# A change to a kernel

A Trainium2 kernel in raw Bass. Each change is traced through the code before it is run; then its result is given, and at the end why.

## The inputs

From the reference program:

~~~python
D_MODEL = 1024
BATCH = 1
SEQ = 512
DEPTH = 1
CHUNK = 64
ROPE_THETA = 10000.0
RMS_EPS = 1e-6
NEG_INF = -1e30
A_HEADS = 8
A_HEAD_DIM = 64
A_WIDTH = A_HEADS * A_HEAD_DIM
IDX_HEADS = 8
IDX_DIM = 64
IDX_ROPE_DIM = 32
TOPK_MAX = 256
SPARSE_Q_BLOCK = 32
B_HEADS = 8
B_NOPE_DIM = 64
B_ROPE_DIM = 32
B_QK_DIM = B_NOPE_DIM + B_ROPE_DIM
B_V_DIM = 64
B_WIDTH = B_HEADS * B_V_DIM
Q_LORA = 384
KV_LORA = 256
DENSE_Q_BLOCK = 128
D_MIX = A_WIDTH + B_WIDTH
IN_SPLITS = (A_WIDTH, A_WIDTH, A_WIDTH, A_WIDTH, IDX_HEADS * IDX_DIM, IDX_DIM, IDX_HEADS,
             Q_LORA, KV_LORA, B_ROPE_DIM, B_WIDTH)
D_IN = 4 * A_WIDTH + IDX_HEADS * IDX_DIM + IDX_DIM + IDX_HEADS + Q_LORA + KV_LORA + B_ROPE_DIM + B_WIDTH
DEPTH_2 = 4
N_MIXERS = 3
BLOCK = 128
N_BUCKETS = 32
MAX_DISTANCE = 128
N_BIAS_CH = 16
DA_HEADS = 8
DA_QK_DIM = 64
DA_V_DIM = 2 * DA_QK_DIM
SB_HEADS = 16
SB_DIM = D_MODEL // SB_HEADS
SW_Q_HEADS = 16
SW_KV_HEADS = 4
SW_DIM = 64
SW_WINDOW = 128
D_FF = 2752
def setup_inputs(seed=0):
    out = dict(first_inputs(seed))
    for name, value in second_inputs(seed + 1).items():
        if name != "x":
            out[name + "_2"] = value
    return out
def setup_inputs(seed=0):
    import zlib
    import numpy as np
    out = dict(_drawn_inputs(seed))
    spreads = {}
    factors = {'norm_gain': 3.956,
     'a_q_norm': 8.0,
     'a_k_norm': 8.0,
     'b_q_latent_norm': 8.0,
     'b_kv_latent_norm': 8.0,
     'b_q_norm': 8.0,
     'b_k_norm': 8.0,
     'sw_sinks_2': 64.0,
     'rel_bias_2': 2.798,
     'attn_norm_2': 8.0,
     'ffn_norm_2': 8.0,
     'da_lambda_2': 8.0,
     'da_subln_2': 8.0,
     'sw_w_qkv_2': 5.435,
     'ffn_conv_b_2': 8.0}
    for name, (base, spread) in spreads.items():
        noise = np.random.default_rng([zlib.crc32(name.encode()), seed]).standard_normal(out[name].shape)
        drawn = base * np.exp(spread * noise) if base else spread * noise
        out[name] = __import__('jax').numpy.asarray(drawn.astype(out[name].dtype))
    for name, factor in factors.items():
        out[name] = (out[name] * factor).astype(out[name].dtype)
    return out
~~~

## The kernel

This version passes the check below. Parts that the changes do not touch are left out, as marked.

~~~python
from contextlib import ExitStack
from itertools import chain as joined
import math
import numpy as np
import concourse.bass as bass
from concourse import mybir
F32 = mybir.dt.float32
F32R = mybir.dt.float32r
ALU = mybir.AluOpType
ACT = mybir.ActivationFunctionType
AX = mybir.AxisListType
P = 128
S = 512
# ... lines 14 to 33 left out
N_CH = 16
SLOTS = 3
LAST_DOWN = f"down{N_LAYERS - 1}"
TOKENS = (slice(0, S // 2), slice(S // 2, S))
RESULT = (slice(0, 4), slice(4, 6), slice(6, 8))
TOEP = 640
# ... lines 40 to 49 left out
MIXER = ("diff", "stick", "window", "diff")
# ... lines 51 to 71 left out
    def at(self, name, k):
        return self.base.get(name, 0) + k
# ... lines 74 to 78 left out
PAIRS_B = B_HEADS // 2
# ... lines 80 to 99 left out
TURNS_AFTER = (1, 0, 0, 0, 0, 0, 0, 0)
PAIRS_AFTER = (0, 1, 2, 2, 2, 2, 2, 1)
def some_after(table, unit, first=0):
    done = first + sum(table[:unit])
    return range(done, done + table[unit])
ROOTS = {"q_latent": (0, 0, TT), "q_b": (1, 0, 32), "kv_latent": (2, 32, TT), "k_b": (3, 32, 32),
         "k_a": (4, 0, 32), "q_a": (5, 32, 32)}
TILES = KT
QK_V = ("qk", "qk", "v") * 4
# ... lines 109 to 115 stand in the diff
WINDOW_V_UNIT = 5
HI_AT = {"diff": {3: (0, 1), 4: (1, 0), 5: (1, 2), 6: (2, 1), 7: (3, 0), 8: (3, 2), 9: (4, 1), 10: (5, 0),
                  11: (5, 2), 12: (6, 1), 13: (7, 0), 14: (8, 0)}}
HI_AT["stick"] = {**HI_AT["diff"], 14: (8, 1)}
HI_AT["window"] = {4: (0, 1), 5: (1, 2), 6: (4, 0), 7: (6, 0), 8: (7, 2)}
def plan_stages():
    def residual(parts):
        return {"piece": 4 * parts, "unit_ready": 8, "unit_taken": 8, "part_used": 4 * (parts - 1),
                "sq_ready": KT, "sq_added": KT - 1, "xh_ready": KT, "xl_ready": KT}
# ... lines 125 to 129 left out
    def mix(mixer):
        n = len(PIECES_OF[mixer])
        t = {"piece": n, "pu_ready": 2 * n, "pu_taken": 2 * n, "su_ready": 8 * TILES, "su_taken": 8 * TILES,
             "r_turned": 1, "rtok_ready": 1, "pv_done": TILES, "oh_ready": TILES, "ol_ready": TILES}
        heads = TILES if mixer == "diff" else 2 * TILES
        t.update({"turned": heads, "at_ready": heads})
        if mixer == "diff":
            t.update(exped=64, rl_ready=8, c1_ready=8, e1_scaled=32, normed=32, o_taken=8, osq_ready=8, osum_done=8,
                     ov_ready=8, oln_ready=8, ors_ready=8, on_ready=8)
# ... lines 139 to 144 stand in the diff
    rtok = {"r_turned": 1, "rtok_ready": 1}
    plan = [("first", {"xh_ready": KT, "xl_ready": KT, "sq_ready": KT, "sq_added": KT - 1}),
            ("norm_in", norm),
            ("index_q", linear(3, 8, **rtok)),
            ("latents_q", linear(1, 2)),
            ("expand_q", linear(2, UQ_UNITS)),
            ("latents_kv", linear(1, 2)),
            ("expand_kv", linear(1, KV_UNITS)),
# ... lines 153 to 170 left out
    stages, at = {}, {}
# ... lines 172 to 176 left out
def piece_ends(stages):
    ends = []
    for name, b in stages.items():
        for j in range(b.totals.get("piece", 0)):
            if name.startswith("mix"):
                ends.append(("pu_ready", b.at("pu_ready", 2 * j + 2)))
# ... lines 183 to 206 left out
def project_bank(m, unit):
    return m.turn[:, 512 * (unit - 2):512 * (unit - 1)] if unit in (2, 3) else m.ring[unit % 2][:]
def index_banks(m):
    return [m.turn[:, 0:512], m.turn[:, 512:1024], m.turn[:, 1024:1536], m.out[:]]
class Memory:
    def __init__(self, nc, ctx):
# ... lines 213 to 236 left out
        sq_at = end - 4096
        self.sq = self.at("sq", [P, 2, S], sq_at)
        self.y = self.at("y", [P, S], sq_at)
# ... lines 240 to 311 left out
        self.qt = [self.at(f"qt{i}", [P, S], o + 32768 + 2048 * i) for i in range(2)]
        self.kt = [self.at(f"kt{i}", [P, S], o + 36864 + 2048 * i) for i in range(2)]
        self.v = [self.at(f"v{i}", [P, TT, 256], o + 40960 + 4096 * i) for i in range(2)]
        self.e = [[self.at(f"e{i}{j}", [P, PACKED], o + 49152 + 10240 * i + 5120 * j) for j in range(2)]
                  for i in range(2)]
        self.aT = [self.at(f"aT{i}", [P, PACKED], o + 69632 + 5120 * i) for i in range(2)]
        self.toep = [self.at(f"toep{i}", [P, 2, S], o + 79872 + 4096 * i) for i in range(2)]
        self.ov = [self.at(f"ov{i}", [P, S], o + 88064 + 2048 * i) for i in range(2)]
        self.od = [self.at(f"od{i}", [P, S], o + 92160 + 2048 * i) for i in range(3)]
        self.z = [self.at(f"z{i}", [P, PACKED], o + 49152 + 5120 * i) for i in range(4)]
        self.sp = [self.at(f"sp{i}", [P, PACKED], o + 69632 + 5120 * i) for i in range(2)]
# ... lines 323 to 331 stand in the diff
        self.hl = self.at("hl", [P, F_TILES, S], o + 45056, F32R)
        self.taps = [[self.at(f"taps{i}{j}", [P, S], o + 90112 + 4096 * i + 2048 * j) for j in range(2)]
                     for i in range(2)]
        self.u = [self.at(f"u{j}", [P, S], sq_at + 2048 * j) for j in range(2)]
        assert end <= nc.sbuf_usable_end, (end, nc.sbuf_usable_end)
        def psum(name, width):
            return ctx.enter_context(nc.psum_tensor(name, [P, width], F32))
        self.ring = [psum(f"ring{i}", 512) for i in range(4)]
        self.turn = psum("turn", 1536)
# ... lines 341 to 348 left out
    def at(self, name, shape, offset, dt=F32):
        self.place[name] = offset
        return self.nc.alloc_sbuf_tensor_at(name, shape, dt, offset=offset)
# ... lines 352 to 363 left out
        ins = pe.matmul(out, stationary, moving, start=first and n == 0, stop=last and n == 2)
    return ins
def tensor_program(pe, m, st, plan):
# ... lines 367 to 376 left out
    def feature_group(slot, half, k, x, out):
        w = slice(k * 256 + half * P, k * 256 + (half + 1) * P)
# ... lines 379 to 383 left out
        for half in range(2):
# ... lines 385 to 391 left out
        for half in range(2):
# ... lines 393 to 399 left out
        for half in range(2):
# ... lines 401 to 405 left out
    def token_group(slot, t, k, out):
        w = slice(k * 256, (k + 1) * 256)
        tok = slice(t * P, (t + 1) * P)
# ... lines 409 to 413 left out
        for half in range(2):
# ... lines 415 to 424 left out
    def bias_diagonals(b):
        for lo, n in ((0, 512), (512, TOEP - 512)):
            ins = pe.matmul(m.turn[0:N_CH, lo:lo + n], m.relb[:], m.onehot[:, lo:lo + n], start=True, stop=True)
# ... lines 428 to 464 left out
    def index_turn(n):
        bank = index_bank(n)
        for t in range(TT):
            src = m.kdup[:, t, :] if n == 0 else m.q_i[:, t, n - 1, :]
            ins = pe.transpose(bank[:, t * P:(t + 1) * P], src, m.ident[:])
# ... lines 470 to 478 left out
    def expand_unit(b, n, j, t, lo, cols, width, tiles, sums=iter(()), first=True, last=True):
        if first:
            wait_unit_free(b, n)
        slot, tok = b.slot("piece", j, SLOTS), slice(t * P, (t + 1) * P)
        out = m.ring[b.slot("unit_ready", n, 4)][:, 0:cols]
        for i, (k, tile) in enumerate(tiles):
            w = slice(k * width + lo, k * width + lo + cols)
# ... lines 486 to 495 left out
    def heads(b):
        for j in range(6):
            wait_piece(b, j)
            slot, c = b.slot("piece", j, SLOTS), j % 2
            for t in range(TT):
                unit, tok = 2 * (j - c) + t, slice(t * P, (t + 1) * P)
# ... lines 502 to 504 left out
                for k in range(4):
                    w = slice(512 * k, 512 * k + 512)
# ... lines 507 to 516 left out
    def index_pair(k):
        f, i = k // (TT - 1), 1 + k % (TT - 1)
        pe.wait_ge(m["ix_taken"], f + 2)
        for j in range(2):
            part = slice(64 * j, 64 * j + 64)
# ... lines 522 to 556 left out
    def turn_heads(out, p, x, j):
        rows = B_QK if p < PAIRS_B else P
        for t in range(TT):
            if p < PAIRS_B:
                src = (m.q_b if x == "q" else m.k_b)[:, 2 * p + j, t, :]
            else:
                src = (m.q_a if x == "q" else m.k_a)[:, t, p - PAIRS_B, :]
            ins = pe.transpose(out[0:rows, t * P:(t + 1) * P], src, m.ident[:])
# ... lines 565 to 573 left out
        for n, unit in enumerate(GATES):
# ... lines 575 to 581 left out
    def attn(b, ob):
# ... lines 583 to 589 left out
        def scores(p):
            taken = UNITS[("prep", p, *pair_preps(p)[-1])] + 1 if p else 0
            pe.wait_ge(m["unit_taken"], b.at("unit_taken", taken))
            for j, i in pair_scores(p):
                if p < PAIRS_B:
                    q, k = m.qp[j][0:B_QK, :], m.kp[j][0:B_QK, :]
                else:
                    half = slice(64 * j, 64 * j + 64)
# ... lines 598 to 657 left out
    def residual(b, xs_of, parts, first=0, groups=4):
        split = "ol_ready" if len(parts) == 1 else "hl_ready"
        tiles = sum(parts)
        for g in range(first, groups):
            for c, nk in enumerate(parts):
# ... lines 663 to 665 left out
                for half in range(2):
# ... lines 667 to 669 left out
                    for k in range(nk):
                        w = slice(k * 256 + half * P, k * 256 + (half + 1) * P)
# ... lines 672 to 684 left out
    def last_features(b, nb):
        def part(unit, c, half, tok):
# ... lines 687 to 690 left out
            for k in range(DOWN_K[c]):
                w = slice(k * 256 + half * P, k * 256 + (half + 1) * P)
# ... lines 693 to 701 left out
        for c in range(len(DOWN_K)):
            wait_piece(b, 3 * len(DOWN_K) + c)
            for _ in part(6, c, 0, slice(0, S)):
# ... lines 705 to 718 left out
    def project(b, mixer, nb):
        yield from first_piece(b, nb, "pu_ready")
        for p, kind in list(enumerate(PIECES_OF[mixer]))[1:]:
# ... lines 722 to 725 left out
            for half in range(2):
                unit = 2 * p + half
                if unit >= 4:
                    pe.wait_ge(m["pu_taken"], b.at("pu_taken", unit - 1 if unit >= 6 else unit - 3))
                out = project_bank(m, unit)
# ... lines 731 to 741 left out
                ins.then_inc(m["pu_ready"], 1)
                yield
    EARLY = 5
    def early_out(b, mb, ol):
# ... lines 746 to 749 left out
        for u in range(4):
            if u % 2 == 0:
                wait_piece(b, u // 2)
            if u < 2:
                pe.wait_ge(m["pu_taken"], mb.at("pu_taken", mb.totals["pu_taken"] - 1 + u))
            else:
                pe.wait_ge(m["su_taken"], mb.at("su_taken", mb.totals["su_taken"] - 3 + u))
# ... lines 757 to 763 left out
                    ins.then_inc(m["unit_ready"], 1)
                yield
    def score_pair(b, t, i, qs, ks, lo, n):
        for j in range(2):
            u = 8 * t + 2 * i + j
            if u < 2:
                pe.wait_ge(m["unit_taken"], b.at("unit_taken", 0))
            else:
                pe.wait_ge(m["su_taken"], b.at("su_taken", u - 1))
# ... lines 773 to 778 stand in the diff
        return ins
    class Work:
        def __init__(self, *parts):
            self.quanta, self.done = joined(*parts), 0
        def fill(self, n):
            for _ in range(n):
                next(self.quanta, None)
            self.done += n
        def fill_to(self, n):
            self.fill(max(0, n - self.done))
# ... lines 789 to 791 left out
    def mix_diff(b, nb, ob):
        work, starts = Work(project(b, "diff", nb), early_out(ob, b, m.ol)), STARTS["diff"]
        def turn(h):
            pe.wait_ge(m["at_ready"], b.at("at_ready", h))
            if h == 0:
                pe.wait_ge(m["pu_taken"], b.at("pu_taken", 4))
# ... lines 798 to 801 left out
        def pv(h):
            pe.wait_ge(m["at_ready"], b.at("at_ready", h + 1))
            pe.wait_ge(m["ov_ready"], b.at("ov_ready", h))
            pe.wait_ge(m["pu_taken"], b.at("pu_taken", V_UNIT[h // 2] + 1))
# ... lines 806 to 813 left out
        for t in range(TILES):
            work.fill_to(starts[t])
            pe.wait_ge(m["pu_taken"], b.at("pu_taken", K_UNIT[t] + 1))
            for i in range(TT):
                score_pair(b, t, i, m.qt[t % 2], m.kt[t % 2], 0, CAUSAL_W[i])
# ... lines 819 to 834 left out
    def mix_stick(b, nb, ob):
        work, starts = Work(project(b, "stick", nb), early_out(ob, b, m.ol)), STARTS["stick"]
        def turn(h):
            pe.wait_ge(m["arg_ready"], b.at("arg_ready", h + 1))
            pe.wait_ge(m["at_ready"], b.at("at_ready", h))
            if h == 0:
                pe.wait_ge(m["pu_taken"], b.at("pu_taken", 4))
            turn_blocks(m.z[h % 4], [x for i in range(TT) for x in CAUSAL_TURN[i]]).then_inc(m["turned"], 1)
        def pv(h):
            pe.wait_ge(m["at_ready"], b.at("at_ready", 2 * h + 2))
            pe.wait_ge(m["ol_ready"], b.at("ol_ready", h))
            pe.wait_ge(m["pu_taken"], b.at("pu_taken", V_UNIT[h // 2] + 1))
# ... lines 847 to 853 left out
        for t in range(TILES + 1):
            if t < TILES:
# ... lines 856 to 858 left out
                pe.wait_ge(m["pu_taken"], b.at("pu_taken", K_UNIT[t] + 1))
                for i in range(TT):
                    score_pair(b, t, i, m.qt[t % 2], m.kt[t % 2], 0, CAUSAL_W[i])
# ... lines 862 to 871 left out
    def mix_window(b, nb, ob):
        work, starts = Work(project(b, "window", nb), early_out(ob, b, m.ol)), STARTS["window"]
        def turn(h):
            pe.wait_ge(m["at_ready"], b.at("at_ready", h))
            pe.wait_ge(m["normed"], b.at("normed", TT * (h + 1)))
            if h == 0:
                pe.wait_ge(m["pu_taken"], b.at("pu_taken", 4))
            turn_blocks(m.e_w[h % 4], [x for i in range(TT) for x in BAND_TURN[i]]).then_inc(m["turned"], 1)
        def pv(h):
            pe.wait_ge(m["at_ready"], b.at("at_ready", 2 * h + 2))
            pe.wait_ge(m["ol_ready"], b.at("ol_ready", h))
            pe.wait_ge(m["pu_taken"], b.at("pu_taken", WINDOW_V_UNIT + 1))
            for i in range(TT):
                for kk in range(max(i - 1, 0), i + 1):
                    at, c = kk * 256 + (i - kk) * P, 64 * (h // 2)
                    for j in range(2):
                        ins = pe.matmul(m.out[64 * j:64 * j + 64, i * P:(i + 1) * P], m.v_w[:, kk, c:c + 64],
                                        m.at_w[j][:, at:at + P], start=kk == max(i - 1, 0), stop=kk == i)
            ins.then_inc(m["pv_done"], 1)
# ... lines 891 to 900 stand in the diff
            if t >= 2:
                pv(t - 2)
            if 1 <= t < TILES + 1:
                if t == 1:
                    work.fill(3)
                turn(2 * t - 2)
                work.fill(2)
                turn(2 * t - 1)
                work.fill(2 if t < TILES else 3)
        work.finish()
    def up(b, nb):
# ... lines 912 to 916 left out
        slot, unit = b.slot("piece", LAST, SLOTS), 2 * LAST
        wait_unit_free(b, unit + 1)
        for k in range(KT):
            w = slice(k * P, (k + 1) * P)
# ... lines 921 to 923 left out
    for name in plan:
# ... lines 925 to 943 left out
        elif name.startswith("mix"):
            run = {"diff": mix_diff, "stick": mix_stick, "window": mix_window}[MIXER[int(name[-1])]]
# ... lines 946 to 955 left out
def pool_program(pool, m, st, n_pieces):
# ... lines 957 to 971 left out
    for p in range(1, n_pieces):
# ... lines 973 to 979 left out
        for q in range(4):
            part = slice(512 * q, 512 * q + 512)
            ins = pool.tensor_tensor(m.wlo[slot][:, part], m.raw[slot][:, part], m.whi[slot][:, part].bitcast(F32),
                                     ALU.subtract)
        ins.then_inc(m["lo_done"], 1)
        for k, half in between.get(p, ()):
# ... lines 986 to 1013 left out
def scalar_program(act, m, d, st, plan, n_pieces, out):
    def split_hi(b, j):
# ... lines 1016 to 1019 left out
        act.activation(m.whi[p % SLOTS][:], m.raw[p % SLOTS][:], ACT.Copy).then_inc(m["hi_done"], 1)
    def split_x(b, k, gain):
        act.activation(m.xh[:, k, :], m.h[:, k, :], ACT.Copy,
# ... lines 1023 to 1028 left out
    def first(b):
        act.preload_act_table_set("natural_log_exp_and_others")
        act.wait_ge(m["gain_landed"], 16)
        for k in range(KT):
            if k % 2 == 0:
                q = k // 2
                part = slice(512 * q, 512 * q + 512)
                act.wait_ge(m[f"first_landed{q}"], 16)
                act.activation(m.whi[0][:, part], m.raw[0][:, part], ACT.Copy).then_inc(m["first_hi"], 1)
# ... lines 1038 to 1050 left out
        n, at, groups = ROOTS[name]
# ... lines 1052 to 1060 left out
    def spread_diagonals():
        act.wait_ge(m["row_stored"], 32)
        for name, n in (("diag", TOEP), ("band", 384)):
            src = bass.AP(tensor=d[f"{name}_row"].tensor, offset=0, ap=[[n, N_CH], [0, P], [1, n]])
            act.dma_start(d[f"{name}_store"], src).then_inc(m["bias_stored"], 16)
    def latent_tile(b, u, k):
        gain = m.cols[:, C_LATENT + k:C_LATENT + k + 1]
        act.wait_ge(m["unit_ready"], b.at("unit_ready", u + 1))
        unit = m.ring[b.slot("unit_ready", u, 4)]
        act.activation(m.ct_h[k][:], unit[:], ACT.Copy, scale=gain).then_inc(m["ct_hi"], 1)
# ... lines 1071 to 1085 left out
    def take_tokens(b, u, dst, lo):
        act.wait_ge(m["unit_ready"], b.at("unit_ready", u + 1))
        for t in range(2 * (u % 2), 2 * (u % 2) + 2):
            unit = m.ring[b.slot("unit_ready", u, 4)][:, 256 * (t % 2):256 * (t % 2) + 256]
            ins = act.activation(dst[:, t, lo:lo + 256], unit, ACT.Copy, scale=m.rtok[:, t:t + 1])
# ... lines 1091 to 1098 left out
        for u, unit in enumerate((2, 3, 6, 7)):
# ... lines 1100 to 1112 left out
    def expand_q(b):
# ... lines 1114 to 1116 left out
        for n in range(UQ_UNITS):
            j, t = divmod(n, TT)
            act.wait_ge(m["unit_ready"], b.at("unit_ready", n + 1))
            act.activation(m.q_b[:, 4 * j:4 * j + 4, t, :],
                           m.ring[b.slot("unit_ready", n, 4)][:, 0:384].rearrange("p (h c) -> p h c", c=B_QK),
                           ACT.Copy, scale=m.latent_scale[:, 1, t:t + 1]).then_inc(m["unit_taken"], 1)
# ... lines 1123 to 1128 left out
    def expand_kv(b):
# ... lines 1130 to 1132 left out
        for n in range(KV_UNITS):
# ... lines 1134 to 1137 left out
            act.activation(m.k_b[:, 4 * half:4 * half + 4, t, 0:B_NOPE], unit[:, :, 0:B_NOPE], ACT.Copy, scale=scale)
            act.activation(m.v_b[:, t, 256 * half:256 * half + 256].rearrange("p (h c) -> p h c", c=64),
                           unit[:, :, B_NOPE:128], ACT.Copy, scale=scale).then_inc(m["unit_taken"], 1)
# ... lines 1141 to 1157 left out
    def heads(b):
        def take(u):
            x, t = (m.k_a, m.q_a, m.v_a)[u // 4], u % 4
            act.wait_ge(m["unit_ready"], b.at("unit_ready", u + 1))
            act.activation(x[:, t], m.ring[b.slot("unit_ready", u, 4)][:].rearrange("p (f c) -> p f c", c=P), ACT.Copy,
# ... lines 1163 to 1193 left out
    def attn(b):
# ... lines 1195 to 1200 left out
        def take_turned(p, j):
# ... lines 1202 to 1204 left out
            act.activation(m.at_1[j][:], m.turn[:, 0:PACKED], ACT.Copy).then_inc(m["at_ready"], 1)
        def out_high(p):
            act.wait_ge(m["o_taken"], b.at("o_taken", p + 1))
            act.activation(m.o1h[(p + 4) % 8][:], m.ot[p % 2][:], ACT.Copy).then_inc(m["oh_ready"], 1)
# ... lines 1209 to 1224 left out
    def load_bias(h):
        src = bass.AP(tensor=d["diag_store"].tensor, offset=2 * h * P * TOEP + P - 1,
                      ap=[[TOEP - 1, P], [P * TOEP, 2], [1, S]])
        act.dma_start(m.toep[h % 2][:], src).then_inc(m[f"toep{h % 2}"], 16)
# ... lines 1229 to 1232 left out
    def tile_exps(b, t, i, e, widths, offs):
        for j in range(2):
            act.wait_ge(m["su_taken"], b.at("su_taken", 8 * t + 2 * i + j + 1))
# ... lines 1236 to 1238 left out
    def mix_diff(b, layer):
# ... lines 1240 to 1244 left out
        for t in range(TILES + 2):
            hi_at(b, "diff", t, 0)
            if 1 <= t < TILES + 1:
# ... lines 1248 to 1250 left out
                act.activation(m.aT[(t - 1) % 2][:], m.turn[:, 0:PACKED], ACT.Copy).then_inc(m["at_ready"], 1)
            if 2 <= t:
                h = t - 2
                act.wait_ge(m["on_ready"], b.at("on_ready", h + 1))
                act.activation(m.oh[:, h, :], m.od[h % 3][:], ACT.Copy, scale=scale).then_inc(m["oh_ready"], 1)
# ... lines 1256 to 1274 left out
    def take_out(b, t):
        act.wait_ge(m["pv_done"], b.at("pv_done", t + 1))
        act.activation(m.oh[:, t, :], m.out[:], ACT.Copy).then_inc(m["oh_ready"], 1)
    def mix_stick(b):
        act.dma_start(m.strict[:], d["strict"]).then_inc(m["strict_landed"], 16)
        split_hi(b, 2)
        def softplus(h):
            t, j = divmod(h, 2)
            sp = m.sp[j][:]
            act.wait_ge(m["su_taken"], b.at("su_taken", 8 * t + 7 + j))
# ... lines 1285 to 1291 left out
        def above_zero(h):
            act.wait_ge(m["su_taken"], b.at("su_taken", 8 * (h // 2) + 7 + h % 2))
# ... lines 1294 to 1314 left out
            if t >= SUMS_AHEAD:
                weights(2 * t - 1)
            if t == TILES - 1:
                above_zero(2 * t + 1)
            if t >= 1:
                take_out(b, t - 1)
            hi_at(b, "stick", t, 2)
    def mix_window(b):
        for q in range(4):
# ... lines 1324 to 1331 stand in the diff
                act.wait_ge(m["pv_done"], b.at("pv_done", h // 2))
            act.activation(m.at_w[h % 2][:], m.turn[:, 0:896], ACT.Copy).then_inc(m["at_ready"], 1)
        for t in range(TILES + 2):
            hi_at(b, "window", t, 0)
            if t < TILES:
                for i in range(TT):
                    tile_exps(b, t, i, lambda j: m.e_w[2 * (t % 2) + j], BAND_W, BAND_OFF)
# ... lines 1339 to 1350 stand in the diff
            act.preload_act_table_set("natural_log_exp_and_others")
        for g in range(4):
            for c in range(parts):
                if not (mixer and g == 0):
                    split_hi(b, g * parts + c + 2)
            for k in (2 * g, 2 * g + 1):
                act.wait_ge(m["unit_taken"], b.at("unit_taken", k + 1))
                if gain is not None:
                    split_x(b, k, gain)
# ... lines 1360 to 1362 left out
                else:
                    square(b, k)
                    act.activation(m.h[:, k, :], m.h[:, k, :], ACT.Copy,
                                   scale=m.cols[:, C_FINAL + k:C_FINAL + k + 1]).then_inc(m["gained"], 1)
    def last_end(b, nb, fb):
        k = KT - 1
        for half, tok in enumerate(TOKENS):
# ... lines 1370 to 1372 left out
            act.activation(m.h[:, k, tok], m.h[:, k, tok], ACT.Copy,
# ... lines 1374 to 1419 left out
def vector_program(dve, m, st, plan):
    class Steps:
        n = 0
        def done(self, ins):
            ins.then_inc(m["dve_step"], 1)
            self.n += 1
        def settle(self):
            dve.wait_ge(m["dve_step"], self.n)
    own = Steps()
    by_vector = vector_pieces(st)
    def chain(ins):
        own.done(ins)
        own.settle()
    def split_lo(b, k, gain):
        dve.wait_ge(m["xh_ready"], b.at("xh_ready", k + 1))
        dve.scalar_tensor_tensor(m.xl[:, k, :], m.h[:, k, :], m.cols[:, gain + k:gain + k + 1],
                                 m.xh[:, k, :].bitcast(F32), ALU.mult, ALU.subtract).then_inc(m["xl_ready"], 1)
# ... lines 1437 to 1447 left out
    def first(b):
        dve.memset(m.ones[:], 1.0).then_inc(m["set_up"], 1)
        for k in range(KT):
            if k % 2 == 0:
                part = slice(256 * k, 256 * k + 512)
                dve.wait_ge(m["first_hi"], k // 2 + 1)
                dve.tensor_tensor(m.wlo[0][:, part], m.raw[0][:, part], m.whi[0][:, part].bitcast(F32),
                                  ALU.subtract).then_inc(m["first_lo"], 1)
# ... lines 1456 to 1462 left out
    def bias_diagonals():
# ... lines 1464 to 1470 left out
        for slot, layer in enumerate(l for l in range(N_LAYERS) if MIXER[l] == "diff"):
            ins = dve.scalar_tensor_tensor(m.neg_lam[:, slot:slot + 1], m.lam_sum[:, 2 * slot + 1:2 * slot + 2],
                                           -lambda_init(layer), m.lam_sum[:, 2 * slot:2 * slot + 1],
                                           ALU.add, ALU.subtract)
# ... lines 1475 to 1491 left out
    def rope(x_all, x1, x2, cos2, sin_2, sin_1, t0, t1a, t1b, t0a, t0b, to=None):
        to_1, to_2 = to or (x1, x2)
        own.done(dve.tensor_tensor(t0, x_all, cos2, ALU.mult))
        own.done(dve.tensor_tensor(t1a, x2, sin_2, ALU.mult))
        own.done(dve.tensor_tensor(t1b, x1, sin_1, ALU.mult))
        own.settle()
        own.done(dve.tensor_tensor(to_1, t0a, t1a, ALU.subtract))
        own.done(dve.tensor_tensor(to_2, t0b, t1b, ALU.add))
        own.settle()
    def newton(name):
        n, at, groups = ROOTS[name]
        part = slice(at, at + groups)
# ... lines 1504 to 1508 left out
    def head_sums(name, squared, sq, width):
        n, at, groups = ROOTS[name]
        part = slice(at, at + groups)
# ... lines 1512 to 1524 left out
    def gain_tables(tables, trig, half, gains):
        w = 2 * half
        for table, at in zip(tables, gains):
            row = lambda lo, n: m.rows[:, at + lo:at + lo + n].unsqueeze(1).broadcast_to([P, TT, n])
            own.done(dve.tensor_tensor(table[:, :, 0:w], trig[:, :, 0:w], row(0, w), ALU.mult))
            own.done(dve.tensor_tensor(table[:, :, w:w + half], trig[:, :, w:w + half], row(half, half), ALU.mult))
            own.done(dve.tensor_tensor(table[:, :, w + half:2 * w], trig[:, :, w:w + half], row(0, half), ALU.mult))
        own.settle()
    def latent_low(b, u, k):
        dve.wait_ge(m["ct_hi"], {4: 2, 2: 4, 3: 6, 0: 8, 1: 10}[k])
        dve.scalar_tensor_tensor(m.ct_l[k][:], ring(b, u)[:], m.cols[:, C_LATENT + k:C_LATENT + k + 1],
                                 m.ct_h[k][:].bitcast(F32), ALU.mult, ALU.subtract).then_inc(m["unit_taken"], 1)
    def index_q(b):
        latent_low(b, 0, 4)
        wait_unit(b, 1)
        dve.tensor_copy(m.misc_f[0:MISC, :], m.ring[1][0:MISC, :]).then_inc(m["unit_taken"], 1)
# ... lines 1541 to 1549 left out
        own.done(dve.tensor_scalar(m.wsc[:], m.misc[:, :, 64:72], float((IDX_DIM * IDX_HEADS) ** -0.5), None, ALU.mult))
# ... lines 1551 to 1556 left out
        own.done(dve.tensor_copy(m.kdup[:, :, 0:64], ki))
        own.done(dve.tensor_copy(m.kdup[:, :, 64:128], ki))
# ... lines 1559 to 1561 left out
        rope(kr, kr[:, :, 0:16], kr[:, :, 16:32], table[:, :, 0:32], table[:, :, 32:48], table[:, :, 48:64],
             t0, t1[:, :, 0:16], t1[:, :, 16:32], t0[:, :, 0:16], t0[:, :, 16:32],
             to=(m.kr[:, :, 0:16], m.kr[:, :, 16:32]))
# ... lines 1565 to 1575 left out
        at = ROOTS[name][1]
# ... lines 1577 to 1582 left out
    def index():
        n = 0
        for k in range(INDEX_PAIRS):
            f, i = k // (TT - 1), 1 + k % (TT - 1)
            for j in range(2):
                h = 2 * f + j
                dve.wait_ge(m["ix_taken"], INDEX_TURNS + n + 1)
                src, w = m.relu[j][i - 1][:], m.wsc[:, i, h:h + 1]
                if h == 0:
                    ins = dve.tensor_scalar(m.acc[i][:], src, w, None, ALU.mult)
                else:
                    dve.wait_ge(m["acced"], n if j else n - 2 * (TT - 1) + 2)
                    ins = dve.scalar_tensor_tensor(m.acc[i][:], src, w, m.acc[i][:], ALU.mult, ALU.add)
# ... lines 1596 to 1598 left out
        for i in range(1, TT):
            diag = m.acc[i][:, P * i:P * i + P]
            own.done(dve.tensor_tensor(diag, diag, m.chunk[:, 3 * P:S], ALU.subtract))
        own.settle()
    def query_norm(name, x):
        chain(dve.tensor_copy(m.q_norm[:, x, :], newton(name)))
    def key_norm(name, x):
        norms = newton(name)
        own.done(dve.tensor_tensor(x[:, :, :, 0:B_NOPE].rearrange("p h t c -> p (h t) c"),
                                   x[:, :, :, 0:B_NOPE].rearrange("p h t c -> p (h t) c"),
                                   norms.unsqueeze(2).broadcast_to([P, 32, B_NOPE]), ALU.mult))
        own.done(dve.tensor_tensor(x[:, :, :, B_NOPE:B_QK], m.kr[:].unsqueeze(1).broadcast_to([P, B_HEADS, TT, B_ROPE]),
                                   norms.rearrange("p (h t) -> p h t", t=TT).unsqueeze(3).broadcast_to(
                                       [P, B_HEADS, TT, B_ROPE]), ALU.mult))
        own.settle()
# ... lines 1614 to 1656 left out
        dve.tensor_tensor(m.gate[:, (u + 4) % 8, :], ring(b, unit)[:], m.r[:], ALU.mult).then_inc(m["unit_taken"], 1)
    def gates(b):
        dve.wait_ge(m["unit_taken"], b.at("unit_taken", 0))
        for n, unit in enumerate(GATES):
# ... lines 1661 to 1676 left out
    def pick_round(t):
        left = [m.acc[i][:] if t == 0 else m.mask[:, BLOCK_OFF[i]:BLOCK_OFF[i] + CAUSAL_W[i]] for i in range(1, TT)]
        own.settle()
        for i in range(1, TT):
            own.done(dve.max(m.w8[:, i - 1, :], left[i - 1]))
        own.settle()
        for i in range(1, TT):
            own.done(dve.match_replace(m.mask[:, BLOCK_OFF[i]:BLOCK_OFF[i] + CAUSAL_W[i]], m.w8[:, i - 1, :],
                                       left[i - 1], PICKED))
    def make_mask():
        own.settle()
        own.done(dve.tensor_copy(m.mask[:, 0:P], m.chunk[:, 3 * P:S]))
        own.done(dve.tensor_scalar(m.mask[:, P:PACKED], m.mask[:, P:PACKED], PICKED / 2, BIG, ALU.is_gt, ALU.mult))
        own.settle()
    def attn(b):
# ... lines 1692 to 1716 left out
        def low(p):
            f = (p + 4) % 8
            dve.wait_ge(m["oh_ready"], b.at("oh_ready", p + 1))
            dve.tensor_tensor(m.o1l[f][:], m.ot[p % 2][:], m.o1h[f][:].bitcast(F32),
                              ALU.subtract).then_inc(m["ol_ready"], 1)
# ... lines 1722 to 1747 left out
    def take_v(b, unit, v, half):
        dve.wait_ge(m["pu_ready"], b.at("pu_ready", unit + 1))
        dve.tensor_tensor(v[:, 2 * half:2 * half + 2, :], project_bank(m, unit).rearrange("p (t c) -> p t c", t=2),
                          rtok_spread(half, 256), ALU.mult).then_inc(m["pu_taken"], 1)
    def take_feature(b, unit, dst, factor):
        dve.wait_ge(m["pu_ready"], b.at("pu_ready", unit + 1))
        dve.scalar_tensor_tensor(dst[:], project_bank(m, unit), factor, m.r[:], ALU.mult,
                                 ALU.mult).then_inc(m["pu_taken"], 1)
    def take_qk_v(b, unit, factor):
# ... lines 1757 to 1763 left out
        elif n % 2 == 0:
            take_feature(b, unit, m.qt[n // 2], factor)
        else:
            take_feature(b, unit, m.kt[n // 2], 1.0)
    def mix_diff(b, layer):
# ... lines 1769 to 1774 left out
        for t in range(TILES + 2):
            if t < TILES:
# ... lines 1777 to 1779 left out
                for i in range(TT):
                    for j in range(2):
                        u, n = 8 * t + 2 * i + j, CAUSAL_W[i]
                        dve.wait_ge(m["su_ready"], b.at("su_ready", u + 1))
                        dve.tensor_tensor_reduce(block(t, j, i), m.ring[2 + j][:, 0:n],
                                                 m.toep[t % 2][:, j, 3 * P - P * i:S], 1.0, 3e38, ALU.add, ALU.min,
                                                 m.nmax[:, t % 2, j, i:i + 1]).then_inc(m["su_taken"], 1)
# ... lines 1787 to 1795 left out
            if 2 <= t:
                h = t - 2
                dve.wait_ge(m["oh_ready"], b.at("oh_ready", h + 1))
                dve.scalar_tensor_tensor(m.ol[:, h, :], m.od[h % 3][:], scale, m.oh[:, h, :].bitcast(F32), ALU.mult,
                                         ALU.subtract).then_inc(m["ol_ready"], 1)
# ... lines 1801 to 1827 left out
    def take_low(b, t):
        dve.wait_ge(m["oh_ready"], b.at("oh_ready", t + 1))
        dve.tensor_tensor(m.ol[:, t, :], m.out[:], m.oh[:, t, :].bitcast(F32), ALU.subtract).then_inc(m["ol_ready"], 1)
    def mix_stick(b):
# ... lines 1832 to 1834 left out
        def sums(h):
# ... lines 1836 to 1838 left out
            for i in range(TT):
                at = slice(BLOCK_OFF[i], BLOCK_OFF[i] + CAUSAL_W[i])
# ... lines 1841 to 1843 left out
            dve.tensor_tensor(z[:], z[:], sp[:], ALU.subtract).then_inc(m["arg_ready"], 1)
        for t in range(TILES + 2):
            if SUMS_AHEAD <= t < TILES + 1:
                sums(2 * t - 2)
            if t < TILES:
                if t >= 2:
                    dve.wait_ge(m["turned"], b.at("turned", 2 * t - 2))
                for i in range(TT):
                    for j in range(2):
                        u, n = 8 * t + 2 * i + j, CAUSAL_W[i]
                        dve.wait_ge(m["su_ready"], b.at("su_ready", u + 1))
                        dve.tensor_tensor(m.z[(2 * t + j) % 4][:, BLOCK_OFF[i]:BLOCK_OFF[i] + n], m.ring[2 + j][:, 0:n],
                                          m.strict[:, S - n:S], ALU.add).then_inc(m["su_taken"], 1)
# ... lines 1857 to 1870 left out
                take_qk_v(b, 3 * t + 4, 0.125)
    def mix_window(b):
        def take(unit):
            if unit >= 12:
                return
            if unit == 4:
                take_rtok(b)
            if unit in (4, 5):
                take_v(b, unit, m.v_w, unit - 4)
# ... lines 1880 to 1895 stand in the diff
                dve.wait_ge(m["exped"], b.at("exped", 8 * t + 8))
            dve.wait_ge(m["sunk"], b.at("sunk", h + 1))
            dve.tensor_tensor(m.lsum[:, t % 2, j, :], m.lsum[:, t % 2, j, :], m.lsink[:, t % 2, j, :],
                              ALU.add).then_inc(m["lsum"], 1)
            dve.wait_ge(m["lsum"], b.at("lsum", h + 1))
            dve.reciprocal(m.rl[:, t % 2, j, :], m.lsum[:, t % 2, j, :]).then_inc(m["rl_ready"], 1)
            dve.wait_ge(m["rl_ready"], b.at("rl_ready", h + 1))
            for i in range(TT):
                row = m.e_w[h % 4][:, BAND_OFF[i]:BAND_OFF[i] + BAND_W[i]]
# ... lines 1905 to 1910 stand in the diff
                if t >= 2:
                    dve.wait_ge(m["turned"], b.at("turned", 2 * t - 2))
                for i in range(TT):
                    for j in range(2):
                        u, (lo, n) = 8 * t + 2 * i + j, BAND[i]
                        dve.wait_ge(m["su_ready"], b.at("su_ready", u + 1))
                        dve.tensor_tensor_reduce(m.e_w[2 * (t % 2) + j][:, BAND_OFF[i]:BAND_OFF[i] + n],
                                                 m.ring[2 + j][:, 0:n], m.wbias[:, 2 * t + j, 256 - n:256], 1.0,
                                                 m.neg_sinks[:, 2 * t + j:2 * t + j + 1], ALU.add, ALU.min,
# ... lines 1920 to 1935 stand in the diff
        slot = p % SLOTS
        dve.wait_ge(m["hi_done"], p)
        dve.tensor_tensor(m.wlo[slot][:], m.raw[slot][:], m.whi[slot][:].bitcast(F32),
                          ALU.subtract).then_inc(m["own_lo"], 1)
    def last_residual(b, nb):
        chain(dve.memset(m.eps[:], EPS))
        for k in range(KT - 1):
            wait_unit(b, k)
            dve.tensor_tensor(m.h[:, k, :], ring(b, k)[:], m.h[:, k, :], ALU.add).then_inc(m["unit_taken"], 1)
# ... lines 1945 to 1948 left out
        for half, tok in enumerate(TOKENS):
# ... lines 1950 to 1975 left out
                dve.tensor_tensor(m.h[:, k, :], ring(b, k)[:], m.h[:, k, :], ALU.add).then_inc(m["unit_taken"], 1)
# ... lines 1977 to 1984 left out
        signal, before = (("tap1", "tap2"), ("tap0", "tap1"))[shift - 1]
# ... lines 1986 to 1988 left out
    def up(b, layer):
        for t in range(UP_PIECES):
# ... lines 1991 to 1999 left out
                dve.tensor_tensor(m.u[g][:], ring(b, 2 * t + g)[:], m.r[:], ALU.mult).then_inc(m["unit_taken"], 1)
# ... lines 2001 to 2012 left out
            dve.tensor_tensor(m.hl[:, t, :], y[:], m.hh[:, t, :].bitcast(F32), ALU.subtract).then_inc(m["hl_ready"], 1)
    def last_up(b, taps):
        n, low, high = 2 * LAST, slice(0, HALF), slice(HALF, P)
        dve.wait_ge(m["unit_ready"], b.at("unit_ready", n + 2))
        dve.tensor_tensor(m.u[0][:], ring(b, n)[:], m.r[:], ALU.mult).then_inc(m["unit_taken"], 2)
# ... lines 2018 to 2029 left out
        dve.tensor_tensor(m.hh[high, LAST, :], y, m.hh[low, LAST, :].bitcast(F32),
                          ALU.subtract).then_inc(m["hl_ready"], 1)
# ... lines 2032 to 2060 left out
def build(nc, d, out, stop=None):
# ... lines 2062 to 2069 left out
    d["diag_store"] = nc.dram_tensor("diag_store", [N_CH, P, TOEP], F32).ap()
# ... lines 2071 to 2114 left out
def mixer_pieces(mixer, w):
    if mixer == "window":
# ... lines 2117 to 2125 left out
def weight_pieces(x):
# ... lines 2127 to 2141 left out
    for l in range(N_LAYERS):
        name = {"diff": "da", "stick": "sb", "window": "sw"}[MIXER[l]]
# ... lines 2144 to 2182 left out
    half = dims // 2
# ... lines 2184 to 2198 left out
    before = (i[None] < i[:, None]).astype(np.float32)
# ... lines 2200 to 2220 left out
~~~

## The check

Each version is built for the chip and then run in the instruction-level simulator with its race detector on. The run must end, and the outputs must be finite and agree with the reference within bounds. A version can fail by a data race, a semaphore race, a deadlock, NaN or inf, wrong values, a read of memory that it has not written, or a refusal by the build. The simulator fills memory that was never written with NaN and refuses most reads of bytes that still belong to an earlier tile.

## Change 1, to the kernel above

~~~diff
--- before.py
+++ after.py
@@ -109,7 +109,7 @@
 PIECES_OF = {"diff": QK_V, "stick": QK_V, "window": ("k", "q", "v", "q", "q", "q")}
 SUMS_AHEAD = 2
 STARTS = {"diff": (24, 47, 70, 92, 115, 139, 163, 184), "stick": (24, 46, 68, 91, 115, 139, 163, 181),
-          "window": (30, 44, 60, 68, 76, 84, 92, 100)}
+          "window": (33, 46, 60, 68, 76, 84, 92, 100)}
 K_UNIT = [6 * (t // 2) + 2 * (t % 2) + 1 for t in range(TILES)]
 V_UNIT = [6 * g + 5 for g in range(TILES // 2)]
 WINDOW_Q_UNIT = [2, 3] + [t + 4 for t in range(2, TILES)]
@@ -139,6 +139,7 @@
         elif mixer == "stick":
             t.update(absed=16, expabs=16, lned=16, above_ready=16, scanned=64, arg_ready=16)
         else:
+            t.update(q_high=16, q_low=16, k_high=8, k_low=8)
             t.update(exped=64, sunk=16, lsum=16, rl_ready=16, normed=64)
         return t
     norm = {"sq_summed": 1, "var_ready": 1, "lnv_ready": 1, "rs_ready": 1, "newton": 2, "r_ready": 1}
@@ -323,9 +324,12 @@
         self.aT_s = [self.at(f"aT_s{i}", [P, PACKED], o + 79872 + 5120 * i) for i in range(2)]
         self.above = self.at("above", [P, PACKED], o + 90112)
         self.strict = self.at("strict", [P, S], o + 95232)
-        self.kd = self.at("kd", [P, 4, S], o + 36864)
+        self.kd = [self.at(f"kd{g}", [P, 2, S], o + (36864, 40960, 88064, 92160)[g], F32R) for g in range(4)]
+        self.qw = [[self.at(f"qw0{j}", [P, S], o + 14336 + 16384 * j, F32R) for j in range(2)],
+                   [self.at(f"qw1{j}", [P, S], sq_at + 2048 * j, F32R) for j in range(2)]]
         self.v_w = self.at("v_w", [P, TT, 256], o + 45056)
         self.e_w = [self.at(f"e_w{i}", [P, 896], o + 49152 + 3584 * i) for i in range(4)]
+        self.kn = [self.at(f"kn{u}", [P, S], o + 49152 + 3584 * (2 + u)) for u in range(2)]
         self.at_w = [self.at(f"at_w{i}", [P, 896], o + 63488 + 3584 * i) for i in range(2)]
         self.wbias = self.at("wbias", [P, N_CH, 256], o + 70656)
         self.hh = self.at("hh", [P, F_TILES, S], o, F32R)
@@ -773,6 +777,16 @@
             part = slice(64 * j, 64 * j + 64)
             pe.matmul(m.ring[2 + j][:, 0:n], qs[part, i * P:(i + 1) * P], ks[part, lo:lo + n],
                       start=True, stop=True).then_inc(m["su_ready"], 1)
+    def stacked_pair(b, t, i, qs, ks, lo, n):
+        for j in range(2):
+            u = 8 * t + 2 * i + j
+            if u < 2:
+                pe.wait_ge(m["unit_taken"], b.at("unit_taken", 0))
+            else:
+                pe.wait_ge(m["su_taken"], b.at("su_taken", u - 1))
+            out, q = m.ring[2 + j][:, 0:n], qs[j][:, i * P:(i + 1) * P]
+            pe.matmul(out, q, ks[:, 0, lo:lo + n], start=True, stop=False)
+            pe.matmul(out, q, ks[:, 1, lo:lo + n], start=False, stop=True).then_inc(m["su_ready"], 1)
     def turn_blocks(src, places):
         for at, to in places:
             ins = pe.transpose(m.turn[:, to:to + P], src[:, at:at + P], m.ident[:])
@@ -891,10 +905,11 @@
         for t in range(TILES + 2):
             if t < TILES:
                 work.fill_to(starts[t])
-                pe.wait_ge(m["pu_taken"], b.at("pu_taken", WINDOW_Q_UNIT[t] + 1))
+                pe.wait_ge(m["q_low"], b.at("q_low", 2 * t + 2))
+                pe.wait_ge(m["k_low"], b.at("k_low", 2 * (t // 2) + 2))
                 for i in range(TT):
                     lo, n = BAND[i]
-                    score_pair(b, t, i, m.qt[t % 2], m.kd[:, t // 2, :], lo, n)
+                    stacked_pair(b, t, i, m.qw[t % 2], m.kd[t // 2], lo, n)
                     work.fill(1)
             elif t == TILES:
                 work.fill(4)
@@ -1324,8 +1339,23 @@
             src = bass.AP(tensor=d["band_store"].tensor, offset=4 * q * P * 384 + P - 1,
                           ap=[[383, P], [P * 384, 4], [1, 256]])
             act.dma_start(m.wbias[:, 4 * q:4 * q + 4, :], src).then_inc(m["wbias_landed"], 16)
+        def keys_high(g):
+            act.wait_ge(m["pu_taken"], b.at("pu_taken", g // 2 + 1))
+            for to in range(2):
+                act.activation(m.kd[g][64 * to:64 * to + 64, 0, :], m.kn[g // 2][64 * (g % 2):64 * (g % 2) + 64, :],
+                               ACT.Copy).then_inc(m["k_high"], 1)
+        def queries_high(t):
+            act.wait_ge(m["pu_taken"], b.at("pu_taken", WINDOW_Q_UNIT[t] + 1))
+            if t >= 2:
+                act.wait_ge(m["su_ready"], b.at("su_ready", 8 * t - 8))
+            for j in range(2):
+                half = slice(64 * j, 64 * j + 64)
+                act.activation(m.qw[t % 2][j][half, :], m.qt[t % 2][half, :], ACT.Copy).then_inc(m["q_high"], 1)
         split_hi(b, 2)
+        keys_high(0)
+        queries_high(0)
         split_hi(b, 3)
+        keys_high(1)
         def weights(h):
             act.wait_ge(m["turned"], b.at("turned", h + 1))
             if h >= 2:
@@ -1339,12 +1369,19 @@
                 for j in range(2):
                     act.activation(m.lsink[:, t % 2, j, :], m.nmax[:, t % 2, j, :], ACT.Exp,
                                    bias=m.sinks[:, 2 * t + j:2 * t + j + 1]).then_inc(m["sunk"], 1)
+            if t == 0:
+                keys_high(2)
+                keys_high(3)
             hi_at(b, "window", t, 1)
+            if t + 1 < TILES and t != 1:
+                queries_high(t + 1)
             if 2 <= t:
                 take_out(b, t - 2)
             if 1 <= t < TILES + 1:
                 weights(2 * t - 2)
                 weights(2 * t - 1)
+            if t == 1:
+                queries_high(t + 1)
             hi_at(b, "window", t, 2)
     def residual(b, parts, gain, mixer=False):
         if parts > 1:
@@ -1880,16 +1917,19 @@
             elif unit >= 2:
                 take_feature(b, unit, m.qt[unit % 2], -0.125)
             else:
-                dve.wait_ge(m["pu_ready"], b.at("pu_ready", unit + 1))
-                for g in range(2):
-                    src = slice(64 * g, 64 * g + 64)
-                    for to in range(2):
-                        ins = dve.tensor_tensor(m.kd[64 * to:64 * to + 64, 2 * unit + g, :], project_bank(m, unit)[src, :],
-                                                m.r[src, :], ALU.mult)
-                        if (g, to) != (1, 1):
-                            own.done(ins)
-                own.settle()
-                ins.then_inc(m["pu_taken"], 1)
+                take_feature(b, unit, m.kn[unit], 1.0)
+        def keys_low(g):
+            dve.wait_ge(m["k_high"], b.at("k_high", 2 * g + 2))
+            half = slice(64 * (g % 2), 64 * (g % 2) + 64)
+            for to in range(2):
+                dve.tensor_tensor(m.kd[g][64 * to:64 * to + 64, 1, :], m.kn[g // 2][half, :],
+                                  m.kd[g][half, 0, :].bitcast(F32), ALU.subtract).then_inc(m["k_low"], 1)
+        def queries_low(t):
+            dve.wait_ge(m["q_high"], b.at("q_high", 2 * t + 2))
+            for j in range(2):
+                half, other = slice(64 * j, 64 * j + 64), slice(64 - 64 * j, 128 - 64 * j)
+                dve.tensor_tensor(m.qw[t % 2][j][other, :], m.qt[t % 2][half, :],
+                                  m.qw[t % 2][j][half, :].bitcast(F32), ALU.subtract).then_inc(m["q_low"], 1)
         def normalise(h):
             t, j = divmod(h, 2)
             if j == 0:
@@ -1905,6 +1945,8 @@
                 dve.tensor_scalar(row, row, m.rl[:, t % 2, j, i:i + 1], None, ALU.mult).then_inc(m["normed"], 1)
         for unit in range(3):
             take(unit)
+        keys_low(0)
+        queries_low(0)
         dve.wait_ge(m["wbias_landed"], 64)
         for t in range(TILES + 2):
             if t < TILES:
@@ -1920,16 +1962,23 @@
                                                  m.nmax[:, t % 2, j, i:i + 1]).then_inc(m["su_taken"], 1)
             if t == 0:
                 take(3)
+                keys_low(1)
             if t == 1:
                 take(5)
             if 1 <= t < TILES + 1:
                 normalise(2 * t - 2)
             if t < TILES and t != 1:
                 take(t + 5 if t else 4)
+            if t == 0:
+                keys_low(2)
+                keys_low(3)
+                queries_low(1)
             if 1 <= t < TILES + 1:
                 normalise(2 * t - 1)
             if t == 1:
                 take(6)
+            if 1 <= t < TILES - 1:
+                queries_low(t + 1)
             if 2 <= t:
                 take_low(b, t - 2)
     def piece_low(p):
~~~

### Trace

1. Diff in order.
   - `STARTS["window"]` rises from 30, 44 to 33, 46.
   - Semaphores `q_high`/`q_low` (16) and `k_high`/`k_low` (8) are added to the window stage.
   - `kd` becomes four F32R tiles `[P,2,S]`. `qw[0..1][j]` are added at o+14336+16384j and sq_at+2048j. `kn[u]` lies over `e_w[2+u]`.
   - `stacked_pair` issues two accumulating matmuls into `ring[2+j]`.
   - PE's waits change from `pu_taken` to `q_low` and `k_low`.
   - ACT gains `keys_high` and `queries_high`.
   - DVE writes `kn` through `take_feature` and gains `keys_low` and `queries_low`. The old `settle` block goes.

2. Space. `kd` occupies 36864–45056 and 88064–96256 relative to o. Neighbours are `qt` up to 36864, `v_w` from 45056 to 49152, `e_w` to 63488, `at_w` to 70656 and `wbias` (16·256·4 = 16384 bytes) to 87040. None overlap `kd`. `kt`, `v`, `ov`, `od` and `strict` share bytes but are not named in the printed window code. `taps` and `hl` belong to the feed-forward stage, and its last reads precede the `r` on which every `take` depends. Placement of small tiles such as `lsum` is left out. No new top address is needed for `kd`: `taps` already reaches o+98304.

3. Arithmetic. For j, `qw[j][half]` holds the high part of q and the other 64 rows hold the low part. `kd[g][:,0]` holds the high part of k on both halves, and `[:,1]` the low part. The two matmuls sum (qh+ql)·kh and (qh+ql)·kl, which is the full product. The key index agrees: old `2*unit+g` is now g with `kn[g // 2]` and half `g % 2`; the tile uses `kd[t // 2]`.

4. Are the operands legal? In `keys_low` the inputs are `kn[g // 2][half,:]` and `kd[g][half,0,:]`, both starting at 64*(g%2). In `queries_low` both inputs start at 64j. The Trainium skill's Vector engine page warns of two SBUF inputs in different quadrants; here they agree, and only the output is shifted, as in the removed key writes. ACT reads and writes SBUF, and F32R outputs match the existing `xh`/`xl` style. Each accumulation group has its own bank, with `start=True` first, and `u` waits for `su_taken` u-1 before reuse.

5. First tile, by hand. DVE takes units 0, 1 and 2, giving `pu_taken` 3. ACT runs `split_hi(b, 2)`, `keys_high(0)` at `pu_taken` 1 and `queries_high(0)` at 3, leaving `k_high` 2 and `q_high` 2. DVE's `keys_low(0)` and `queries_low(0)` wait for exactly those, then give `k_low` 2 and `q_low` 2, as PE requires at t=0. Unit 2 lies within 30 quanta, since the old wait on `pu_taken` 3 passed after 30. Can 33 block? Units 3 to 5 need at most `pu_taken` 2 and piece 2, whose ACT split comes first. No cycle shows there.

6. DVE reads `kn` and `qt`, which DVE itself wrote. The skill says its drain does not protect such a read. Here `keys_high` waits for `pu_taken` g//2+1 and DVE then waits for `k_high`, so completion is established through ACT. The same holds for q: `queries_high` waits for `WINDOW_Q_UNIT[t] + 1`.

7. Do `e_w[2]` and `e_w[3]` destroy `kn`? Tile 0 writes `e_w[0]` and `e_w[1]`. Tile 1 is the first to write 2 and 3. DVE's t=0 ends with `keys_low(2)`, `keys_low(3)`, the latter after `k_high` 8, so ACT's last read is complete, and then `queries_low(1)`: PE waits for its `q_low` 4 before the t=1 scores, and DVE's tile-1 writes wait for those scores through `su_ready`, so DVE's own reads are complete too.

8. Tile 1 and deadlock. PE now waits for `q_low` 4 before any t=1 score. `queries_low(1)` follows `take(4)`, which needs unit 4. Is unit 4 issued by quantum 46? In the old kernel t=1 started at 44, one pair was issued, `fill(1)` made 45, and u=10 waited for `su_taken` 9. That needed DVE's first t=1 reduce, which follows `take(4)`. The old pass therefore puts unit 4 within 45, so 46 suffices. On ACT, `keys_high(2)`, `keys_high(3)` and `hi_at` for piece 4 precede `queries_high(1)`; piece 4's slot needs unit 3, which is also before quantum 46. The loader's waits are left out.

9. Later at t=1, `take(5)` precedes `normalise(0)`, which `turn(0)` needs. Old quanta by then were 44+4+3 = 51; new are 46+4+3 = 53. ACT delays `queries_high(2)` until after `weights(1)`, matching DVE's `take(6)` after `normalise(1)`: `turn(1)` is not held up by a unit issued later. By `fill_to(60)` at t=2 unit 6 is issued, then `q_low` 6 arrives.

10. Middle trip, t=2. ACT's `queries_high(3)` waits for `pu_taken` 8, so `weights(2)` now waits for `take(7)`. PE's `turn(3)` needs `weights(2)`, but it already needed `normalise(3)`, which follows `take(7)`. Unit 7 was thus already due before `turn(3)`, with 60+4+2 quanta in both versions. `normalise(2)` and `turn(2)` come earlier and need nothing from it.

11. Last trip. At t=6 `take(11)` feeds `queries_high(7)` and `queries_low(7)`, giving `q_high` 16 and `q_low` 16. The unchanged `turn(11)` condition already required unit 11. DVE's call is limited by `t < TILES - 1`, ACT's by `t + 1 < TILES`; counts are 16 each, and keys give 8 each.

12. Reuse of `qw`. `queries_high(t)` waits for `su_ready` 8t-8: 8 for t=2, 48 for t=7, the last matmul of tile t-2. DVE's half follows through `q_high`. For `qt`, `take(6)` overwrites slot 0 after `queries_low(0)` had waited for ACT; `take(7)` follows `queries_low(1)`.

13. `qw[0]` lies where `oh[:,7]` and `ol[:,7]` would be if those tiles start at o and o+16384; the declaration is left out. Those are written only after `pv_done` 8, beyond tile 6's scores, as PE matmuls complete in program order. `qw[1]` shares `sq`/`u`. The preceding norm has consumed `sq` before `r` exists, and the next squares follow the mixer.

14. Could a wait be met by different increments? `q_high` and `k_high` are raised only by ACT, `q_low` and `k_low` only by DVE, in tile order with cumulative targets. Creation of the semaphores is left out.

15. No fault is met. The riskiest access is DVE's tile-1 write over `kn`, closed against ACT's reads by `dve.wait_ge(m["k_high"], b.at("k_high", 2 * g + 2))` at g=3. The schedule point `q_low` 4 is covered by quantum 46. The forecast is that the version passes, with residual doubt in the unseen address declarations.

Verdict before the run: it passes the check (chance of passing: 82 in 100).

### Result

The version passed the check. It also gave the right result on a Trainium2 chip.

## Why change 1 passed

A near version deadlocked:

~~~text
DeadlockException: Deadlock detected!
simulate(): machine quiescent with 20 timeline(s) still parked — deadlock:
  core 0 I-1361: parked on SemWait { wait: SyncWait { sync_type: semaphore, id: 121, ant_name: Some("hi_done"), wait_mode: sem_ge_imm, wait_value: Some(127), wait_reg: None }, receive_overhead_ns: 35 }
  core 0 I-17741: parked on SemWait { wait: SyncWait { sync_type: semaphore, id: 154, ant_name: Some("at_ready"), wait_mode: sem_ge_imm, wait_value: Some(41), wait_reg: None }, receive_overhead_ns: 12 }
[cut]
~~~

From that version to this one:

~~~diff
--- before.py
+++ after.py
@@ -1374,5 +1374,5 @@
                 keys_high(3)
             hi_at(b, "window", t, 1)
-            if t + 1 < TILES:
+            if t + 1 < TILES and t != 1:
                 queries_high(t + 1)
             if 2 <= t:
@@ -1381,4 +1381,6 @@
                 weights(2 * t - 2)
                 weights(2 * t - 1)
+            if t == 1:
+                queries_high(t + 1)
             hi_at(b, "window", t, 2)
     def residual(b, parts, gain, mixer=False):
~~~

The easiest break was ACT's queue at t=1. `queries_high(2)` waits for `WINDOW_Q_UNIT[t] + 1`, that is `pu_taken` 7, so for unit 6. At t=1 DVE runs `take(6)` only after `normalise(1)`, and PE has issued at most 46+4+3+2 = 55 quanta when it reaches `turn(1)`; `fill_to(60)` comes at t=2. `turn(1)` waits for `at_ready` 1, which ACT's `weights(0)` raises.

The near version called `queries_high(2)` before `weights(0)`. ACT then waited for unit 6, PE waited in `turn(1)` for `weights(0)`, and PE had not yet issued unit 6: a cycle.

The message fits. `at_ready` 41 is likely `turn(1)`: with a window base of 40 (the mixers before it give 8 and 16; the remaining 16 is inferred, since the base is not printed), 41 is 40+1. The parked wait on `hi_done` 127 is likely a consequence. No printed line names ACT's own parked wait.

The passing version skips t=1 with `t + 1 < TILES and t != 1` and calls `queries_high(t + 1)` after `weights(2 * t - 1)`. Later trips keep the early call because DVE takes that unit between the two `normalise` calls. The rule, from the code: an in-order engine must not wait for a unit ahead of work that the unit's issuer needs first.

The trace in hindsight. The forecast was right. Step 9 decided it: ACT delays `queries_high(2)` past `weights(1)`, matching `take(6)` after `normalise(1)`. It names the ordering but does not write out the cycle that the near run shows; step 10 shows why the later trips can call early. Recounted: 51 and 53 quanta, 60+4+2 = 66, `su_ready` 8 and 48, and counts of 16 and 8 hold. Steps 2, 8, 13 and 14 rested partly on left-out placements, loader waits and semaphore creation; the pass settles those for the simulator, and the separate chip run gave the right result.

To carry over. When an engine with in-order work gets a new wait for a projected unit, check on each trip, especially an irregular one, whether the issuer can reach that unit without the work queued behind the wait.
